# A change to a kernel

A Trainium2 kernel in Tile for eight cores. Each change is traced through the code before it is run; then its result is given, and at the end why.

## The inputs

From the reference program:

~~~python
D_MODEL = 1024
BATCH = 1
SEQ = 256
DEPTH = 2
GRID_W = 64
CTX_LEN = 256
HEAD_DIM = D_MODEL // 16
N_ATT_HEADS = 6
N_ATT_KV = 2
N_NA_HEADS = 4
N_RET_HEADS = 6
ATT_Q = N_ATT_HEADS * HEAD_DIM
ATT_KV = N_ATT_KV * HEAD_DIM
NA_W = N_NA_HEADS * HEAD_DIM
RET_W = N_RET_HEADS * HEAD_DIM
MIX_W = ATT_Q + NA_W + RET_W
IN_COLS = ATT_Q + 2 * ATT_KV + 3 * NA_W + 4 * RET_W
Q_BLOCK = 128
NA_WIN_ROWS = 8
NA_WIN_COLS = 16
RET_CHUNK = 128
ROPE_THETA = 10000.0
N_EXPERTS = 16
N_EXPERT_GROUPS = 4
TOP_GROUPS = 1
TOP_K = 2
D_EXPERT = 512
EPS = 1e-6
NEG_INF = -1e30
kernel_name = 'hybrid_diffusion_trunk'
_drawn_inputs = setup_float32
def setup_float32(seed: int = 0) -> dict:
    key = jax.random.key(0)
    ks = jax.random.split(key, 21)
    nrm = jax.random.normal
    f = jnp.float32
    sd = D_MODEL ** -0.5
    decay_init = jnp.log(2.0 ** (5.0 + jnp.arange(N_RET_HEADS, dtype=f)) - 1.0)
    return {
        'x': nrm(ks[0], (BATCH, SEQ, D_MODEL), f),
        'c': nrm(ks[1], (BATCH, D_MODEL), f),
        'ctx': nrm(ks[2], (BATCH, CTX_LEN, D_MODEL), f),
        'c_ctx': nrm(ks[3], (D_MODEL,), f),
        'w_ada': nrm(ks[4], (DEPTH, D_MODEL, 6 * D_MODEL), f) * (0.5 * sd),
        'b_ada': 0.02 * nrm(ks[5], (DEPTH, 6 * D_MODEL), f),
        'norm1_g': 1.0 + 0.02 * nrm(ks[6], (DEPTH, D_MODEL), f),
        'norm2_g': 1.0 + 0.02 * nrm(ks[7], (DEPTH, D_MODEL), f),
        'w_in': nrm(ks[8], (DEPTH, D_MODEL, IN_COLS), f) * sd,
        'q_norm_g': 1.0 + 0.02 * nrm(ks[9], (DEPTH, HEAD_DIM), f),
        'k_norm_g': 1.0 + 0.02 * nrm(ks[10], (DEPTH, HEAD_DIM), f),
        'na_rpb': 0.1 * nrm(ks[11], (DEPTH, N_NA_HEADS, 2 * NA_WIN_ROWS - 1, 2 * NA_WIN_COLS - 1), f),
        'ret_decay': decay_init[None, None, :] + 0.05 * nrm(ks[12], (DEPTH, 2, N_RET_HEADS), f),
        'mix_g': 1.0 + 0.02 * nrm(ks[13], (DEPTH, MIX_W), f),
        'w_out': nrm(ks[14], (DEPTH, MIX_W, D_MODEL), f) * MIX_W ** -0.5,
        'w_router': nrm(ks[15], (D_MODEL, N_EXPERTS), f) * sd,
        'b_router': 0.01 * nrm(ks[16], (N_EXPERTS,), f),
        'w_exp1': nrm(ks[17], (DEPTH, N_EXPERTS, D_MODEL, D_EXPERT), f) * sd,
        'w_exp3': nrm(ks[18], (DEPTH, N_EXPERTS, D_MODEL, D_EXPERT), f) * sd,
        'w_exp2': nrm(ks[19], (DEPTH, N_EXPERTS, D_EXPERT, D_MODEL), f) * D_EXPERT ** -0.5,
        'final_g': 1.0 + 0.02 * nrm(ks[20], (D_MODEL,), f),
    }
def setup_float32(seed=0):
    import zlib
    import numpy as np
    out = dict(_drawn_inputs(seed))
    spreads = {}
    factors = {'q_norm_g': 8.0, 'k_norm_g': 8.0, 'na_rpb': 2.988, 'mix_g': 2.745, 'final_g': 2.939}
    for name, (base, spread) in spreads.items():
        noise = np.random.default_rng([zlib.crc32(name.encode()), seed]).standard_normal(out[name].shape)
        drawn = base * np.exp(spread * noise) if base else spread * noise
        out[name] = __import__('jax').numpy.asarray(drawn.astype(out[name].dtype))
    for name, factor in factors.items():
        out[name] = (out[name] * factor).astype(out[name].dtype)
    return out
def setup_inputs():
    return {k: jnp.asarray(v).astype(jnp.bfloat16) for k, v in setup_float32(0).items()}
~~~

## The kernel

This version passes the check below. Parts that the changes do not touch are left out, as marked.

~~~python
import contextlib
import numpy as np
import ml_dtypes
from concourse import bass, mybir
from concourse.expressions_rust import smin, smax
F32 = mybir.dt.float32
BF = mybir.dt.bfloat16
FR = mybir.dt.float32r
F16 = mybir.dt.float16
I32 = mybir.dt.int32
AF = mybir.ActivationFunctionType
OP = mybir.AluOpType
AX = mybir.AxisListType
GROUPS = [list(range(8))]
CORES = ("core_a", "core_b", "hbm")
EPS = 1e-6
NEG = -1e30
def input_shard_spec():
    return {
        "mix_g": (None, CORES),
        "w_exp1": (None, CORES, None, None),
        "w_exp3": (None, CORES, None, None),
        "w_exp2": (None, CORES, None, None),
    }
def _consts():
# ... lines 26 to 34 left out
    cs = np.clip(col - 8, 0, 48)
    ok = (col[None] >= cs[:, None]) & (col[None] < cs[:, None] + 16)
    m = np.where(ok, 0.0, NEG).T
    mask = np.tile(m, (2, 1))
    J = np.zeros((128, 8))
    for rho in range(7):
        J[10 - rho, rho] = 1
    E = np.zeros((128, 192))
    for t in range(31):
        E[t, t + 48] = E[32 + t, t + 112] = 1
    iota = np.tile(np.arange(128), (128, 1))
    ums = []
    for T in (64, 32):
        U = np.zeros((128, 128))
# ... lines 49 to 54 left out
    row, colp = np.floor(t / 64), t % 64
    inv = (np.float32(10000.0) ** (-np.arange(16, dtype=np.float32) / 16)).astype(np.float32)
    C = np.zeros((128, 256), np.float32)
    S = np.zeros((128, 256), np.float32)
# ... lines 59 to 63 left out
    cf = np.concatenate([C, S], 1).astype(np.float32)
    p = np.arange(128)[:, None]
    q = np.arange(256)[None]
    df, db, mf, mb = [], [], [], []
    for kc in range(2):
# ... lines 69 to 77 left out
def kernel(tc, ins, outs):
# ... lines 79 to 97 left out
    with es:
        ET = mybir.EngineType
# ... lines 100 to 106 left out
        def ps(tag, shape=(128, 512), dt=F32, bufs=None):
            return pp.tile(list(shape), dt, name=tag, tag=tag, bufs=bufs)
        chain = []
        def bulk(out, in_):
            d = nc.sync.dma_start(out=out, in_=in_)
            if len(chain) >= 2:
                tc.add_manual_dep(d.ins, chain[-2].ins.name,
                                  mybir.DependencyInfo(mybir.DependencyClass.Sync, mybir.DependencyReason.DATA),
                                  reason="paced weight stream")
            chain.append(d)
        def hold_bulk(ins):
            chain.extend([ins, ins])
        r128 = lambda ap: ap.rearrange("(c p) -> c p", p=128)
        rowsA = cp.tile([16, 128], BF, name="rowsA")
        nc.scalar.dma_start(out=rowsA[0:8, :], in_=r128(ins["c"][0, :]))
        nc.sync.dma_start(out=rowsA[8:16, :], in_=r128(ins["c_ctx"][:]))
        cb = cp.tile([128, 1032], BF, name="cb")
# ... lines 124 to 130 left out
        xf = ap_.tile([128, 4, 1024], BF, name="xf", tag="big8a")
        nc.sync.dma_start(out=xf[:, 0:2, :], in_=ins["x"][0, :, :].rearrange("(b p) d -> p b d", p=128))
        nc.sync.dma_start(out=xf[:, 2:4, :], in_=ins["ctx"][0, :, :].rearrange("(b p) d -> p b d", p=128))
        rowsB = cp.tile([64, 128], BF, name="rowsB")
# ... lines 135 to 146 left out
        def load_ada(l, ms):
            if l not in w_ada:
                w_ada[l] = wp.tile([128, 6, 8, 128], BF, name="w_ada", tag="w_ada")
            src = ins["w_ada"][l, :, :].rearrange("(k p) (m c) -> p m k c", p=128, c=1024)
            for m in ms:
                bulk(w_ada[l][:, m, :, :], src[:, m, :, bass.ds(pid * 128, 128)])
        w_in, w_stage, w_out, w1, w3, w2 = [], [], [], [], [], []
        def load_win(l, gate):
            if not gate:
                if l == 0:
                    w_stage.append(ep.tile([128, 4, 8, 128], BF, name="w_stage", tag="H"))
            ws = w_stage[l]
            W = ins["w_in"][l, :, :].rearrange("(k p) c -> p k c", p=128)
# ... lines 160 to 167 left out
        def convert_win(l, parts):
            if len(w_in) == l:
                w_in.append(wp.tile([128, 4, 8, 128], FR, name="w_in", tag="w_in"))
            for i in parts:
                nc.gpsimd.tensor_copy(w_in[l][:, i, :, :], w_stage[l][:, i, :, :])
        def load_wout(l):
            wo = wp.tile([128, 8, 1024], BF, name="w_out", tag="w_out")
            src = ins["w_out"][l, :, :].rearrange("(k p) c -> p k c", p=128)
            for i in range(4):
                bulk(wo[:, 2 * i : 2 * i + 2, :], src[:, 2 * i : 2 * i + 2, :])
            w_out.append(wo)
        def load_experts(l, es_=(0, 1)):
            if 0 in es_:
                w1.append([]); w3.append([]); w2.append([])
            a1, a3, a2 = w1[l], w3[l], w2[l]
            for e in es_:
                for nm, lst, K in (("w_exp1", a1, 8), ("w_exp3", a3, 8), ("w_exp2", a2, 4)):
                    t1 = wp.tile([128, K, 4096 // K], BF, name=f"{nm}_{e}", tag=f"{nm}_{e}")
                    src = ins[nm][l, e, :, :].rearrange("(k p) c -> p k c", p=128)
                    for i in range(2):
                        ks = slice(i * K // 2, (i + 1) * K // 2)
                        bulk(t1[:, ks, :], src[:, ks, :])
                    lst.append(t1)
        load_ada(0, (0, 1))
        load_win(0, False)
        xs = ap_.tile([64, 1024], BF, name="xs", tag="kT")
        nc.sync.dma_start(out=cb[:, 384:1032], in_=cbd[:, 384:1032])
        nc.sync.dma_start(out=xs[0:32, :], in_=ins["x"][0, bass.ds(pid * 32, 32), :])
        nc.sync.dma_start(out=xs[32:64, :], in_=ins["ctx"][0, bass.ds(pid * 32, 32), :])
        load_win(0, True)
        cf = cp.tile([128, 512], F32, name="cf")
        bulk(cf[:], cfd[:, :])
        c16 = cp.tile([128, 3072], F16, name="c16")
# ... lines 201 to 204 left out
        rd_bf = cp.tile([128, 2, 2, 2], BF, name="rd_bf")
# ... lines 206 to 209 left out
        rpb_sb = cp.tile([15, 2, 2, 64], BF, name="rpb_sb")
# ... lines 211 to 216 left out
        wr_bf = cp.tile([128, 8, 16], BF, name="wr_bf")
        br_bf = cp.tile([64, 16], BF, name="br_bf")
        def load_router():
            nc.gpsimd.dma_start(out=wr_bf[:], in_=ins["w_router"][:, :].rearrange("(k p) e -> p k e", p=128))
            nc.gpsimd.dma_start(out=br_bf[:], in_=ins["b_router"][:].unsqueeze(0).broadcast_to([64, 16]))
        nc.scalar.preload_act_table_set("natural_log_exp_and_others")
        epst = cp.tile([128, 3], F32, name="epst")
# ... lines 224 to 226 left out
        fr_c = cp.tile([128, 640], FR, name="fr_c")
        onesf = cp.tile([128, 128], F32, name="onesf")
        nc.vector.memset(onesf[:], 1.0 / 1024)
        ones_bf = cp.tile([128, 128], BF, name="ones_bf")
        nc.vector.memset(ones_bf[:], 1.0)
        wn_f = ap_.tile([128, 2, 128], F32, name="wn_f", tag="rot1")
# ... lines 233 to 241 left out
        vpad = ap_.tile([128, 4, 2, 128], FR, name="vpad")
        wr = cp.tile([128, 8, 16], F32, name="wr")
        br = cp.tile([64, 16], F32, name="br")
        mods = {}
        cols = cp.tile([128, 80], F32, name="cols")
        s4 = cp.tile([128, 8, 4], BF, name="s4")
        def mod_matmul(l, ms):
            pm = ps("S", (128, len(ms), 4), bufs=2)
            for i, m in enumerate(ms):
                for k in range(8):
                    nc.tensor.matmul(pm[:, i, :], w_ada[l][:, m, k, :], s4[:, k, :], start=(k == 0), stop=(k == 7))
            return pm
        def mod_mine(l, ms, pm):
            n = len(ms)
            b0 = 56 + 6 * l + ms[0]
            mm = mod_tiles[l, ms[0]]
            nc.vector.tensor_reduce(mm[:], pm[:].rearrange("p m (v h) -> p m v h", h=2), axis=AX.X, op=OP.add)
            nc.vector.tensor_add(mm[:], mm[:], cols[:, b0 : b0 + n].unsqueeze(2).broadcast_to([128, n, 2]))
        def mod_alloc(l, ms):
            n = len(ms)
            mod_tiles[l, ms[0]] = cp.tile([128, n, 2], F32, name=f"mod_mine{l}{ms[0]}")
            return cp.tile([128, 8, 2 * n], F32, name=f"mod_all{l}{ms[0]}")
        def mod_send(cc, sem, l, ms, ma):
            mm = mod_tiles[l, ms[0]]
            inc = cc.remote_dma_broadcast_einops(ma[:], mm[:].rearrange("p m v -> p (m v)"), remote_sem=sem, repeat="R p f -> S p R f")
            def wait():
                cc.wait_inc(sem, inc, acquire=[ma[:]])
                md = mods.setdefault(l, {})
                for i, m in enumerate(ms):
                    md[("sh1", "sc1", "gt1", "sh2", "sc2", "gt2")[m]] = ma[:, :, 2 * i : 2 * i + 2]
            return wait
        xch = contextlib.ExitStack()
        es.enter_context(xch)
        def open_exchange(sems, *bufs):
            xch.close()
            return xch.enter_context(tc.collective(replica_groups=GROUPS, shared_outs=[b[:] for b in bufs], sems=sems))
        mod_tiles = {}
        def mod_coef(l, i):
            cA = cp.tile([128, 8, 2], F32, name=f"coef{l}{i}")
            g = cols[:, 16 + 16 * i + 8 * l : 24 + 16 * i + 8 * l].unsqueeze(2).broadcast_to([128, 8, 2])
            nc.vector.scalar_tensor_tensor(cA[:], mods[l][("sc1", "sc2")[i]], 1.0, g, op0=OP.add, op1=OP.mult)
            mods[l][("A1", "A2")[i]] = cA[:]
        def bc(v, n, sl=slice(0, 8)):
            k = sl.stop - sl.start
            return v[:, sl, 0:n].unsqueeze(3).broadcast_to([128, k, n, 32])
        def tok(t):
            return t.rearrange("p c (v j) -> p c v j", j=32)
        ssq = cp.tile([128, 4], F32, name="ssq")
        rhl = cp.tile([128, 4, 2], F32, name="rhl")
        rb = cp.tile([128, 4], BF, name="rb")
        junk = ap_.tile([128, 2, 1024], BF, name="junk", tag="big8b")
        Dx = ap_.tile([128, 8, 128], BF, name="Dx", tag="gs")
        tmp = cp.tile([128, 2, 8], F32, name="silu_t")
        cv = cols[:, 0:16].rearrange("p (v c) -> p v c", v=2)
        s4v = s4[:].rearrange("p c (v h) -> p v c h", h=2)
        def square_row(b, eng):
            if eng == "act":
                nc.scalar.activation(junk[:, 1, :], xf[:, b, :], AF.Square, accum_out=ssq[:, b : b + 1])
            else:
                nc.vector.scalar_tensor_tensor(junk[:, 0, :], xf[:, b, :], 1.0, xf[:, b, :], op0=OP.mult, op1=OP.mult, accum_out=ssq[:, b : b + 1])
        def rstd_diag(v):
            sl = slice(2 * v, 2 * v + 2)
            nc.scalar.activation(ssq[:, sl], ssq[:, sl], AF.Ln, bias=epst[:, 0:1], scale=1.0 / 1024)
            nc.scalar.activation(ssq[:, sl], ssq[:, sl], AF.Exp, scale=-0.5)
            nc.vector.tensor_copy(rb[:, sl], ssq[:, sl])
            nc.vector.tensor_copy(rhl[:, sl, 0], rb[:, sl])
            nc.vector.tensor_sub(rhl[:, sl, 1], ssq[:, sl], rhl[:, sl, 0])
            nc.vector.tensor_mul(Dx[:, 4 * v : 4 * v + 4, :], ident.unsqueeze(1).broadcast_to([128, 4, 128]),
                                 rhl[:, sl, :].rearrange("p b h -> p (b h)").unsqueeze(2).broadcast_to([128, 4, 128]))
        def warm(n):
            wps = ps("o", (128, 384))
            for _ in range(n):
                nc.tensor.matmul(wps[:], ident, cb[:, 0:384], start=True, stop=True)
        def first_mod():
            pr_a = ps("S", (128, 16), BF, bufs=2)
# ... lines 317 to 321 left out
            square_row(1, "act")
            nc.vector.tensor_scalar(tmp[:], tmp[:], 1.0, None, op0=OP.add)
            nc.vector.reciprocal(tmp[:], tmp[:])
            nc.vector.tensor_mul(tmp[:], tmp[:], cv)
# ... lines 326 to 343 left out
        G0 = ep.tile([128, 8, 2, 8, 32], FR, name="G", tag="G")
        xnT = G0[:].rearrange("p c v r j -> p c v (r j)")
        def normalised(v, p):
            pn = ps("A", (128, 2, 256), bufs=4)
            for i in range(2):
                c = 2 * p + i
                for b in range(2):
                    for h in range(2):
                        nc.tensor.matmul(pn[:, i, b * 128 : b * 128 + 128], xf[:, 2 * v + b, c * 128 : c * 128 + 128],
                                         Dx[:, 4 * v + 2 * b + h, :], start=(i == 0 and b == 0 and h == 0), stop=(h == 1), skip_group_check=True)
            return pn
        pxn = {}
        for p in range(4):
# ... lines 357 to 360 left out
            for c in (2 * p, 2 * p + 1):
                for v in range(2):
# ... lines 363 to 366 left out
                    else:
                        nc.vector.tensor_scalar(xnT[:, c, v, :], i_, a_, b_, op0=OP.mult, op1=OP.add)
        x = sp.tile([128, 8, 64], F32, name="xT")
        pxt = ps("S", (128, 8, 64), BF, bufs=2)
        for c in range(8):
            nc.tensor.transpose(pxt[:, c, :], xs[:, c * 128 : (c + 1) * 128], ident[0:64, 0:64])
        nc.scalar.copy(x[:], pxt[:])
        lg = cp.tile([128, 2, 2, 2], F32, name="lg")
        lt = cp.tile([128, 2, 2, 2], F32, name="lt")
# ... lines 376 to 379 left out
        biasT = [cp.tile([128, 2, 2, 256], BF, name=f"biasT{l}") for l in range(2)]
        def na_rows():
            nc.gpsimd.tensor_copy(rpb_sb[:, :, :, 32:63], rpb_sb[:, :, :, 0:31])
            p1 = ps("A", (63, 4, 8), bufs=4)
            for i in range(4):
                nc.tensor.matmul(p1[:, i, :], rpb_sb[:, i // 2, i % 2, 0:63], Jc, start=True, stop=True)
            s1 = cp.tile([63, 4, 6], BF, name="na_s1")
            nc.vector.tensor_copy(s1[0:32, :, :], p1[0:32, :, 1:7])
            nc.vector.tensor_copy(s1[32:63, :, :], p1[32:63, :, 0:6])
            return s1
        def na_tables(s1):
            for b in range(4):
                pb = ps("A", (128, 16, 4, 8), bufs=4)
                for i in range(16):
                    q = b * 16 + i
                    nc.tensor.matmul(pb[:, i, :, 0:6], Ec[:, 63 - q : 191 - q], s1[:], start=True, stop=True, skip_group_check=True)
                warm(2)
                for l in range(2):
# ... lines 398 to 403 left out
        def ret_table(l):
            M = ap_.tile([128, 4, 2, 256], F32, name="retM", tag="big8a")
            tb = ap_.tile([128, 4, 256], F32, name="ret_tb", tag="big8b")
# ... lines 407 to 417 left out
        def attention(role, l, nv, G, ysend, arm_mod):
# ... lines 419 to 422 left out
            A = lambda shape=(128, 512): ps("A", shape, bufs=4)
            S_ = lambda shape=(128, 512): ps("S", shape, bufs=2)
            if l == 0:
                for h in range(2):
                    pad = vpad[:, :, h, 64 - 64 * h : 128 - 64 * h]
                    nc.gpsimd.tensor_scalar(pad, ident[:, 0:64].unsqueeze(1).broadcast_to([128, 4, 64]), 0.0, 1.0 if soft else 0.0, op0=OP.mult, op1=OP.add)
            if role == "ret":
                M = ret_table(l)
            pq, pk = S_(), S_()
            for c in range(8):
                nc.tensor.matmul(pq[:, 0:nq], wi[:, 0, c, :], hv[:, c, 0:nv, :], start=(c == 0), stop=(c == 7))
                nc.tensor.matmul(pk[:], wi[:, 1, c, :], hv[:, c, :, :], start=(c == 0), stop=(c == 7))
            pv = A((128, 4, 128))
            def vproj(kc):
                v, r0 = divmod(kc, 2)
                for c in range(8):
                    nc.tensor.matmul(pv[:, kc, :], hv[:, c, v, r0 * 128 : r0 * 128 + 128], wi[:, 2, c, :], start=(c == 0), stop=(c == 7))
            def vstore():
                nc.scalar.copy(vpad[:, :, 0, 0:64], pv[:, :, 0:64])
                nc.scalar.copy(vpad[:, :, 1, 64:128], pv[:, :, 64:128])
            qT = ap_.tile([128, 512], FR, name="qT", tag="qT")
            kT = ap_.tile([128, 512], FR, name="kT", tag="kT")
            if role == "att":
                z = [(pq, nq, qT, cols[:, 70 + l : 71 + l]), (pk, 512, kT, cols[:, 72 + l : 73 + l])]
                sqs, rstds, pmss = [], [], []
                for i, (p, w, dst, g) in enumerate(z):
                    sq = ap_.tile([128, 512], FR, name="asq", tag=("asq", "osq")[i])
# ... lines 450 to 452 left out
                for i, (p, w, dst, g) in enumerate(z):
                    pms = A()
                    nc.tensor.matmul(pms[:, 0:w], blk_r, sqs[i][:, 0:w], start=True, stop=True)
                    rstd = ap_.tile([128, 512], F32, name="arstd", tag=("arstd", "big8b")[i])
                    nc.scalar.activation(rstd[:, 0:w], pms[:, 0:w], AF.Ln, bias=epst[:, 0:1])
# ... lines 458 to 461 left out
                qn = ap_.tile([128, 2, 256], FR, name="qn", tag="qn")
                rot = ap_.tile([128, 2, 256], F32, name="rot", tag="gs")
                t1 = ap_.tile([128, 2, 256], F32, name="rot1", tag="big8a")
                prot = A((128, 2, 256))
                for i, (p, w, dst, g) in enumerate(z):
                    nc.vector.scalar_tensor_tensor(qn[:, i, :], p[:, 0:256], g, rstds[i][:, 0:256], op0=OP.mult, op1=OP.mult)
                    nc.tensor.matmul(prot[:, i, :], swap_r, qn[:, i, :], start=(i == 0), stop=True, skip_group_check=True)
                    if w > 256:
                        nc.vector.scalar_tensor_tensor(dst[:, 256:512], p[:, 256:512], g, rstds[i][:, 256:512], op0=OP.mult, op1=OP.mult)
# ... lines 471 to 476 left out
            else:
                nc.scalar.mul(qT[:, 0:nq], pq[:, 0:nq], 0.125)
                if role == "na":
                    nc.scalar.copy(kT[:], pk[:])
                else:
                    nc.vector.tensor_copy(kT[:], pk[:])
                vproj(0)
                if role == "na" and l == 0:
                    s1 = na_rows()
                for kc in range(1, 4):
                    vproj(kc)
                vstore()
                if role == "na" and l == 0:
                    na_tables(s1)
            if role == "ret":
# ... lines 492 to 494 left out
                gs = ap_.tile([128, 512], F32, name="gs", tag="gs")
# ... lines 496 to 499 left out
            def smax_mm(v, h, alloc):
                hp = slice(64 * h, 64 * h + 64)
                tiles = [alloc((128, 2, 256))] if v else [alloc(), alloc()]
                for qc in range(2):
                    q0 = v * 256 + qc * 128
                    if v:
                        nc.tensor.matmul(tiles[0][:, qc, :], qT[hp, q0 : q0 + 128], kT[hp, 256:512], start=True, stop=True, skip_group_check=True)
                    elif role == "att":
                        nc.tensor.matmul(tiles[qc][:], qT[hp, q0 : q0 + 128], kT[hp, :], start=True, stop=True)
                    else:
                        t = tiles[qc]
                        nc.tensor.matmul(t[:], qT[hp, q0 : q0 + 128], kT[hp, :], start=True, stop=False, skip_group_check=True)
                        for kc in range(2):
                            nc.tensor.matmul(t[:, kc * 128 : kc * 128 + 128], biasT[l][:, kc, h, qc * 128 : qc * 128 + 128],
                                             ident, start=False, stop=True, skip_group_check=True)
                return tiles
            def smax_red(tiles):
                negm = ap_.tile([128, 2], F32, name="negm", tag="negm", bufs=2)
                if len(tiles) == 1:
                    nc.vector.tensor_reduce(negm[:], tiles[0][:], axis=AX.X, op=OP.max, negate=True)
                else:
                    for qc in range(2):
                        nc.vector.tensor_reduce(negm[:, qc : qc + 1], tiles[qc][:], axis=AX.X, op=OP.max, negate=True)
                D = ap_.tile([128, 2, 128], BF, name="D", tag="D", bufs=4)
                nc.vector.tensor_mul(D[:], ident.unsqueeze(1).broadcast_to([128, 2, 128]), negm[:].unsqueeze(2).broadcast_to([128, 2, 128]))
                return D
            def st_mm(v, h, k2):
                hp = slice(64 * h, 64 * h + 64)
                pT = A((128, 2, 256))
                for i in range(2):
                    kc = k2 + i
                    nc.tensor.matmul(pT[:, i, :], kT[hp, kc * 128 : kc * 128 + 128], qT[hp, v * 256 : v * 256 + 256],
                                     start=i == 0, stop=not soft, skip_group_check=True)
                if role == "na" and v == 0 and k2 == 0:
                    nc.tensor.matmul(pT[:], ident, biasT[l][:, :, h, :], start=False, stop=False, skip_group_check=True)
                return pT
            def weights_(v, h, k2, pT, D):
                P = ap_.tile([128, 2, 256], FR, name="P", tag="P", bufs=3)
                if soft:
                    nc.tensor.matmul(pT[:], ones_bf[:], D[:].rearrange("p a b -> p (a b)").unsqueeze(1).broadcast_to([128, 2, 256]),
                                     start=False, stop=True, skip_group_check=True)
                    nc.scalar.activation(P[:], pT[:], AF.Exp)
                else:
                    mk = k2 if v == 0 else k2 - 2
                    nc.vector.tensor_mul(P[:], pT[:], M[:, mk : mk + 2, h, :])
                return P
            def pv_mm(v, h, k2, P):
                t = po[h] if soft else po[0]
                last = (k2 == 2) and (soft or h == 1)
                for i in range(2):
                    nc.tensor.matmul(t[:, v * 256 : v * 256 + 256], vpad[:, k2 + i, h, :], P[:, i, :],
                                     start=id(t) not in started, stop=last and i == 1, skip_group_check=True)
                    started.add(id(t))
            y = ap_.tile([128, 512], F32, name="y", tag="qn")
            osq = [ap_.tile([128, 2, 256], FR, name="osq", tag=t) for t in ("osq", "asq")]
            r_ = ap_.tile([128, 512], F32, name="hrstd", tag="arstd")
            def norm_sq(v):
                for h in range(len(po)):
                    nc.scalar.activation(osq[v][:, h, :], po[h][:, v * 256 : v * 256 + 256], AF.Square)
            def norm_a(v):
                qs = slice(v * 256, v * 256 + 256)
                pms = A()
                if soft:
                    for h in range(2):
                        nc.tensor.matmul(pms[:, 0:256], wnorm_r[h], osq[v][:, h, :], start=h == 0, stop=h == 1)
                    nc.scalar.activation(r_[:, qs], pms[:, 0:256], AF.Ln)
                else:
                    nc.tensor.matmul(pms[:, 0:256], blk_r, osq[v][:, 0, :], start=True, stop=True)
                    nc.scalar.activation(r_[:, qs], pms[:, 0:256], AF.Ln, bias=epst[:, 0:1])
                nc.scalar.activation(r_[:, qs], r_[:, qs], AF.Exp, scale=-0.5)
            def norm_b(v):
                qs = slice(v * 256, v * 256 + 256)
                g = cols[:, 68 + l : 69 + l]
                if soft:
                    for h in range(2):
                        hp = slice(64 * h, 64 * h + 64)
                        nc.vector.scalar_tensor_tensor(y[hp, qs], po[h][hp, qs], g[hp, :], r_[hp, qs], op0=OP.mult, op1=OP.mult)
                else:
                    nc.vector.tensor_mul(r_[:, qs], r_[:, qs], gs[:, qs])
                    nc.vector.scalar_tensor_tensor(y[:, qs], po[0][:, qs], g, r_[:, qs], op0=OP.mult, op1=OP.mult)
                yv = y[:, qs].rearrange("p (s j) -> p s j", j=32)
                nc.scalar.copy(ysend[:, :, v, 0, :], yv)
                nc.vector.tensor_sub(ysend[:, :, v, 1, :], yv, ysend[:, :, v, 0, :])
            D, T_, P = {}, {}, {}
            if nv == 2:
                if soft:
                    m1_ = [smax_mm(1, h, S_) for h in range(2)]
                    m0_ = smax_mm(0, 0, A)
                    for h in range(2):
                        D[1, h] = smax_red(m1_[h])
                    D[0, 0] = smax_red(m0_)
                for h in range(2):
                    T_[1, h] = st_mm(1, h, 2)
                for h in range(2):
                    P[1, h] = weights_(1, h, 2, T_[1, h], D.get((1, h)))
                if soft:
                    D[0, 1] = smax_red(smax_mm(0, 1, S_))
                for k2 in (0, 2):
                    T_[0, 0, k2] = st_mm(0, 0, k2)
                for h in range(2):
                    pv_mm(1, h, 2, P[1, h])
            else:
                if soft:
                    D[0, 0] = smax_red(smax_mm(0, 0, S_))
                for k2 in (0, 2):
                    T_[0, 0, k2] = st_mm(0, 0, k2)
                if soft:
                    D[0, 1] = smax_red(smax_mm(0, 1, S_))
            for k2 in (0, 2):
                P[0, 0, k2] = weights_(0, 0, k2, T_[0, 0, k2], D.get((0, 0)))
            if nv == 2:
                norm_sq(1)
            for k2 in (0, 2):
                T_[0, 1, k2] = st_mm(0, 1, k2)
            if nv == 2:
                norm_a(1)
            P[0, 1, 0] = weights_(0, 1, 0, T_[0, 1, 0], D.get((0, 1)))
            for k2 in (0, 2):
                pv_mm(0, 0, k2, P[0, 0, k2])
            P[0, 1, 2] = weights_(0, 1, 2, T_[0, 1, 2], D.get((0, 1)))
            for k2 in (0, 2):
                pv_mm(0, 1, k2, P[0, 1, k2])
            if nv == 2:
                norm_b(1)
                arm_mod()
            norm_sq(0)
            norm_a(0)
            norm_b(0)
        msk = {}
        def moe(l, T, H, gr, msend, after_select):
            mask = sp.tile([T, 8, 2], BF, name="mask", tag="mask")
            nc.vector.tensor_scalar(mask[:], gr[:], 0.0, None, op0=OP.is_gt)
            warm(10)
            ppos = ps("l", (128, 9, 2))
            nc.tensor.matmul(ppos[:, 1:9, :], ones_bf[0:T, :], mask[:, 0:1, :].broadcast_to([T, 8, 2]), start=True, stop=False, skip_group_check=True)
            nc.tensor.matmul(ppos[:, 0:8, :], Ums[T], mask[:], start=False, stop=False, skip_group_check=True)
            for R in range(1, 8):
                nc.tensor.matmul(ppos[:, R + 1 : 9, :], ones_bf[0:T, :], mask[:, R : R + 1, :].broadcast_to([T, 8 - R, 2]),
                                 start=False, stop=(R == 7), skip_group_check=True)
            posf = sp.tile([128, 9, 2], F32, name="posf", tag="posf")
            nc.vector.tensor_scalar(posf[:], ppos[:], 512.0, None, op0=OP.add)
            nc.vector.tensor_scalar(posf[:, 8, :], ppos[:, 8, :], 0.0, None, op0=OP.add)
            ghl = sp.tile([T, 8, 2, 2], BF, name="ghl", tag="ghl")
            nc.gpsimd.tensor_copy(ghl[:, :, :, 0], gr[:])
            nc.gpsimd.tensor_sub(ghl[:, :, :, 1], gr[:], ghl[:, :, :, 0])
            cnt = sp.tile([128, 2], I32, name="cnt", tag="cnt")
            msk[l] = (posf, ghl)
            nc.vector.tensor_reduce(cnt[:, 0:1], posf[:, 8, :], axis=AX.X, op=OP.max)
            nc.vector.tensor_scalar(cnt[:, 1:2], cnt[:, 0:1], 65, None, op0=OP.subtract)
            nc.vector.tensor_scalar(cnt[:, 1:2], cnt[:, 1:2], 6, None, op0=OP.arith_shift_right)
            moe_pass(l, T, H, msend, after_select)
            return cnt
        def moe_pass(l, T, H, msend, after_select):
            posf, ghl = msk[l]
            nh = 128 // T
            cq = 8 // nh
            N = 8 * T
            big = ap_.tile([128, 2, 2048], BF, name="selhg", tag="big8a")
            Sel = big[:, 0, :].rearrange("p (r e s) -> p r e s", r=8, e=2)
            hgT = big[:, 1, :].rearrange("p (c e s) -> p c e s", c=8, e=2)
            pos = posf[:, 0:8, :]
            for R in range(8):
                for e in range(2):
                    eng = nc.gpsimd if (2 * R + e) % 8 in (3, 6) else nc.vector
                    eng.tensor_scalar(Sel[:, R, e, :], iota_b, pos[:, R, e : e + 1], None, op0=OP.is_equal)
            warm(4)
            def gather(tiles):
                for ci in range(2):
                    for R in range(8):
                        for q, c0, t in tiles:
                            c = c0 + ci
                            nc.tensor.matmul(t[:, ci, :], H[q * T : q * T + T, R, c * 128 : c * 128 + 128],
                                             Sel[q * T : q * T + T, R, :, :].rearrange("p e s -> p (e s)"),
                                             start=(ci == 0 and R == 0), stop=(R == 7), skip_group_check=True)
                for i, (q, c0, t) in enumerate(tiles):
                    ch = q * cq + c0
                    eng = nc.vector.tensor_copy if i % 2 else nc.scalar.copy
                    eng(hgT[:, ch : ch + 2, :, :].rearrange("p c e s -> p c (e s)"), t[:])
            gt = lambda tag: ps(tag, (128, 2, 256), bufs={"A": 4, "S": 2}[tag])
            if nh == 2:
                for cp in range(2):
                    gather([(0, 2 * cp, gt("A")), (1, 2 * cp, gt("S"))])
            else:
                gather([(0, 0, gt("A")), (1, 0, gt("S")), (2, 0, gt("A")), (3, 0, gt("S"))])
            acts = []
            for e in range(2):
                pf = []
                for w, tag in ((w1, "A"), (w3, "S")):
                    t = ps(tag, (128, 4, 128), bufs={"A": 4, "S": 2}[tag])
                    for hc in range(4):
                        for c in range(8):
                            nc.tensor.matmul(t[:, hc, :], w[l][e][:, c, hc * 128 : hc * 128 + 128], hgT[:, c, e, :], start=(c == 0), stop=(c == 7))
                    pf.append(t)
                s_ = ap_.tile([128, 4, 128], F32, name="s_", tag="P", bufs=3)
                nc.scalar.activation(s_[:], pf[0][:], AF.Silu)
                a_ = ap_.tile([128, 4, 128], BF, name=f"act{e}", tag=("qT", "kT")[e])
                nc.vector.tensor_mul(a_[:], s_[:], pf[1][:])
                acts.append(a_)
            pg = ps("o", (128, 2, 2))
            for e in range(2):
                for R in range(8):
                    nc.tensor.matmul(pg[:, e, :], Sel[0:T, R, e, :], ghl[:, R, e, :], start=(R == 0), stop=(R == 7))
            gcol = sp.tile([128, 2], F32, name="gcol", tag="gcol")
            nc.vector.tensor_reduce(gcol[:], pg[:], axis=AX.X, op=OP.add)
            pst = ps("l", (128, 2, N), BF)
            for e in range(2):
                for R in range(8):
                    nc.tensor.transpose(pst[:, e, R * T : R * T + T], Sel[0:T, R, e, :], ident[0:T, 0:T])
            SelT = ap_.tile([128, 2, N], BF, name="SelT", tag="asq")
            nc.scalar.copy(SelT[:], pst[:])
            y2 = []
            for e in range(2):
                y = ap_.tile([128, 1024], BF, name=f"y2_{e}", tag=("arstd", "qn")[e])
                for hf in range(2):
                    py = ps("A", bufs=4)
                    for hc in range(4):
                        nc.tensor.matmul(py[:], acts[e][:, hc, :], w2[l][e][:, hc, hf * 512 : hf * 512 + 512], start=(hc == 0), stop=(hc == 3))
                    if hf:
                        nc.vector.tensor_scalar(y[:, 512:1024], py[:], gcol[:, e : e + 1], None, op0=OP.mult)
                    else:
                        nc.scalar.activation(y[:, 0:512], py[:], AF.Copy, scale=gcol[:, e : e + 1])
                y2.append(y)
            after_select()
            for d in range(8):
                po2 = ps("A", bufs=4)
                for e in range(2):
                    nc.tensor.matmul(po2[:, 0:N], y2[e][:, d * 128 : d * 128 + 128], SelT[:, e, :], start=(e == 0), stop=(e == 1))
                o_ = msend[:, d // 4, :, (d % 4) * T : (d % 4) * T + T]
                i_ = po2[:, 0:N].rearrange("p (s t) -> p s t", t=T)
                if d % 2:
                    nc.vector.tensor_copy(o_, i_)
                else:
                    nc.scalar.copy(o_, i_)
        def moe_over(l, T, H, msend):
            posf, ghl = msk[l]
            nh = 128 // T
            F = 1024 // nh
            N = 8 * T
            pos = posf[:, 0:8, :]
            nc.vector.tensor_scalar(pos, pos, -64.0, None, op0=OP.add)
            big = ap_.tile([128, 4, 1024], BF, name="selo", tag="big8a")
            Sel = big[:, 0, :].rearrange("p (r s) -> p r s", r=8)
            hg, hgT, y = big[:, 1, :], big[:, 2, :].rearrange("p (c s) -> p c s", c=8), big[:, 3, :]
            A = lambda shape=(128, 512), dt=F32: ps("A", shape, dt, bufs=4)
            S_ = lambda shape=(128, 512), dt=F32: ps("S", shape, dt, bufs=2)
            halves = (slice(0, 64), slice(64, 128))
            for R in range(8):
                for e in range(2):
                    nc.vector.tensor_scalar(Sel[:, R, halves[e]], iota_b[:, 0:64], pos[:, R, e : e + 1], None, op0=OP.is_equal)
            pgt = [A() for _ in range(2)]
            for R in range(8):
                for q in range(nh):
                    f = q * F
                    nc.tensor.matmul(pgt[f // 512][:, f % 512 : f % 512 + F], Sel[q * T : q * T + T, R, :], H[q * T : q * T + T, R, :],
                                     start=(R == 0 and f % 512 == 0), stop=(R == 7), skip_group_check=True)
            nc.vector.tensor_copy(hg[:, 0:512], pgt[0][:])
            nc.scalar.copy(hg[:, 512:1024], pgt[1][:])
            pt = S_((128, 8, 128), BF)
            for c in range(8):
                nc.tensor.transpose(pt[:, c, :], hg[:, c * 128 : c * 128 + 128], ident)
            nc.scalar.copy(hgT, pt[:])
            s_ = ap_.tile([128, 512], F32, name="so", tag="P", bufs=3)
            a_ = ap_.tile([128, 512], BF, name="acto", tag="qT")
            for e in range(2):
                p1, p3 = A(), S_()
                for t, w in ((p1, w1), (p3, w3)):
                    for c in range(8):
                        nc.tensor.matmul(t[:], hgT[:, c, :], w[l][e][:, c, :], start=(c == 0), stop=(c == 7))
                hp = halves[e]
                nc.scalar.activation(s_[hp, :], p1[hp, :], AF.Silu)
                nc.vector.tensor_mul(a_[hp, :], s_[hp, :], p3[hp, :])
            pat = A((128, 4, 128), BF)
            for hc in range(4):
                nc.tensor.transpose(pat[:, hc, :], a_[:, hc * 128 : hc * 128 + 128], ident)
            aT = ap_.tile([128, 4, 128], BF, name="actoT", tag="kT")
            nc.scalar.copy(aT[:], pat[:])
            pg = ps("o", (128, 2, 2))
            pst = ps("l", (128, N), BF)
            for R in range(8):
                nc.tensor.matmul(pg[:].rearrange("p e h -> p (e h)"), Sel[0:T, R, :], ghl[:, R, :, :].rearrange("p e h -> p (e h)"), start=(R == 0), stop=(R == 7))
                nc.tensor.transpose(pst[:, R * T : R * T + T], Sel[0:T, R, :], ident[0:T, 0:T])
            gcol = sp.tile([128, 2], F32, name="gcol", tag="gcol")
            nc.vector.tensor_reduce(gcol[:], pg[:], axis=AX.X, op=OP.add)
            SelT = ap_.tile([128, N], BF, name="SelTo", tag="asq")
            nc.scalar.copy(SelT[:], pst[:])
            for e in range(2):
                hp = halves[e]
                for hf in range(2):
                    py = A()
                    for hc in range(4):
                        nc.tensor.matmul(py[:], aT[:, hc, :], w2[l][e][:, hc, hf * 512 : hf * 512 + 512], start=(hc == 0), stop=(hc == 3))
                    nc.vector.tensor_scalar(y[hp, hf * 512 : hf * 512 + 512], py[hp, :], gcol[hp, e : e + 1], None, op0=OP.mult)
            for d in range(8):
                po2 = A()
                nc.tensor.matmul(po2[:, 0:N], y[:, d * 128 : d * 128 + 128], SelT[:], start=True, stop=True)
                o_ = msend[:, d // 4, :, (d % 4) * T : (d % 4) * T + T]
                nc.vector.tensor_add(o_, po2[:, 0:N].rearrange("p (s t) -> p s t", t=T), o_)
        for l in range(2):
            nv = 2 if l == 0 else 1
            T = 32 * nv
            md = mods[l]
            if l == 0:
                G = G0
            else:
                hm = sp.tile([128, 8, 64], FR, name="hm", tag="hm")
                xa1 = sp.tile([128, 8, 64], F32, name="xa1", tag="xa")
                sq1 = sp.tile([128, 8, 64], FR, name="sq1", tag="sq")
                for b in range(2):
                    sl = slice(4 * b, 4 * b + 4)
                    nc.scalar.activation(sq1[:, sl, :], x[:, sl, :], AF.Square)
                    nc.vector.tensor_mul(tok(xa1[:, sl, :]), tok(x[:, sl, :]), bc(md["A1"], 2, sl))
                pr = ps("S", (128, 64), bufs=2)
                for c in range(8):
                    nc.tensor.matmul(pr[:], ones1024_r, sq1[:, c, :], start=(c == 0), stop=(c == 7))
                rs = sp.tile([128, 64], F32, name="rs", tag="rs")
                nc.scalar.activation(rs[:], pr[:], AF.Ln, bias=epst[:, 0:1])
                nc.scalar.activation(rs[:], rs[:], AF.Exp, scale=-0.5)
                for b in range(2):
                    sl = slice(4 * b, 4 * b + 4)
                    nc.vector.tensor_mul(xa1[:, sl, :], xa1[:, sl, :], rs[:].unsqueeze(1).broadcast_to([128, 4, 64]))
                    nc.vector.tensor_add(tok(hm[:, sl, :]), tok(xa1[:, sl, :]), bc(md["sh1"], 2, sl))
                warm(14)
                for p in range(4):
                    sl = slice(2 * p, 2 * p + 2)
                    inc = cc.remote_dma_broadcast_einops(G[:, sl, :, :, :].rearrange("p c v r j -> p (c v) r j"),
                                                         hm[:, sl, :].rearrange("p c (v j) -> p (c v) j", j=32),
                                                         remote_sem=cc.sems[p], repeat="R p m j -> S p m R j")
                for p in range(4):
                    cc.wait_inc(cc.sems[p], inc, acquire=[G[:, 2 * p : 2 * p + 2, :, :, :]])
                hold_bulk(cc.last_trigger)
                load_experts(1)
            ysend = ep.tile([128, 8, nv, 2, 32], BF, name="ysend", tag="ysend")
            def arm_mod():
                if l == 0:
                    mod_mine(0, (2, 3, 4, 5), mod_matmul(0, (2, 3, 4, 5)))
            def arms():
                run = lambda role: attention(role, l, nv, G, ysend[:], arm_mod)
                if l == 0:
                    with tc.If(na > 0) as c1:
# ... lines 839 to 852 left out
            if l == 0:
                ma = mod_alloc(0, (2, 3, 4, 5))
                yr = ep.tile([128, 8, nv, 2, 32], BF, name="yr", tag="yr")
# ... lines 856 to 866 left out
            shb = sp.tile([128, 8, T], F32, name="shb", tag="shb")
            nc.gpsimd.tensor_copy(tok(shb[:]), bc(mods[l]["sh2"], nv))
            H = ep.tile([128, 8, 8 * T], BF, name="H", tag="H")
            gr = ep.tile([T, 8, 2], F32, name="gr", tag="gr")
            if l == 0:
                shared = ep.tile([128, 2, 4096], BF, name="wst_mr", tag="G")
# ... lines 873 to 876 left out
            else:
                mr = ep.tile([128, 2, 8, 4 * T], BF, name="mr", tag="G")
                fr = wp.tile([32, 8, 1024], BF, name="fr", tag="w_in")
# ... lines 880 to 885 left out
            x1 = sp.tile([128, 8, T], F32, name="x1", tag=f"x1_{l}")
            xa = sp.tile([128, 8, T], F32, name="xa", tag="xa")
            sq = sp.tile([128, 8, T], FR, name="sq", tag="sq")
            for b in range(2):
                pw = ps("A", (128, 4, T), bufs=4)
                for m in range(4):
                    d = b * 4 + m
                    for r in range(8):
                        for hl in range(2):
                            nc.tensor.matmul(pw[:, m, :], w_out[l][:, r, d * 128 : d * 128 + 128], yr[:, r, :, hl, :],
                                             start=(r == 0 and hl == 0), stop=(r == 7 and hl == 1))
                sl = slice(b * 4, b * 4 + 4)
                ta = sp.tile([128, 4, T], F32, name="ta", tag="ta", bufs=2)
# ... lines 899 to 905 left out
            lgc = sp.tile([T, 16], F32, name="lgc", tag="lgc")
# ... lines 907 to 910 left out
            rs = sp.tile([128, T], F32, name="rs", tag="rs")
# ... lines 912 to 916 left out
            prt = ps("o", (T, 1))
            nc.tensor.matmul(prt[:], rs[0:1, :], onesf[0:1, 0:1], start=True, stop=True)
            nh = 128 // T
            cq = 8 // nh
            hb = sp.tile([128, cq, nh, T], BF, name="hb", tag="hb")
            xh = sp.tile([128, 8, T], F32, name="xh", tag="hm")
            nc.vector.tensor_mul(xh[:], xa[:], rs[:].unsqueeze(1).broadcast_to([128, 8, T]))
            for q in range(nh):
                sl = slice(q * cq, q * cq + cq)
                nc.vector.tensor_add(hb[:, :, q, :].rearrange("p c (v j) -> p c v j", j=32), tok(xh[:, sl, :]), bc(md["sh2"], nv, sl))
            pth = ps("A", (128, cq, 128), BF, bufs=4)
            for c in range(cq):
                nc.tensor.transpose(pth[:, c, :], hb[:, c, :, :].rearrange("p q t -> p (q t)"), ident)
            h2b = ep.tile([128, cq * 128], BF, name="h2b", tag="ysend")
            nc.scalar.copy(h2b[:], pth[:].rearrange("p c d -> p (c d)"))
            inc = cc.remote_dma_broadcast_einops(H[:], h2b[:], remote_sem=cc.sems[0], repeat="R p f -> S p R f")
            cc.wait_inc(cc.sems[0], inc, acquire=[H[:]])
            rt = lambda nm, shp: sp.tile(shp, F32, name=nm, tag=nm)
            rst = rt("rst", [T, 1])
            nc.vector.tensor_scalar(rst[:], prt[:], 1024.0, None, op0=OP.mult)
            lgt = rt("lgt", [T, 16]); nm = rt("nm", [T, 1]); e = rt("e", [T, 4, 4]); eq = rt("eq", [T, 4, 4])
            m1 = rt("m1", [T, 4]); m2 = rt("m2", [T, 4]); gsc = rt("gsc", [T, 4]); gmx = rt("gmx", [T, 1])
            nc.vector.scalar_tensor_tensor(lgt[:], plg[:], rst[:], lgc[:], op0=OP.mult, op1=OP.add)
            nc.vector.tensor_reduce(nm[:], lgt[:], axis=AX.X, op=OP.max, negate=True)
            nc.scalar.activation(e[:].rearrange("p a b -> p (a b)"), lgt[:], AF.Exp, bias=nm[:])
            nc.scalar.preload_act_table_set("silu_and_others")
            nc.vector.tensor_reduce(m1[:], e[:], axis=AX.X, op=OP.max)
            nc.vector.tensor_tensor(eq[:], e[:], m1[:].unsqueeze(2).broadcast_to([T, 4, 4]), op=OP.is_ge)
            nc.vector.scalar_tensor_tensor(eq[:], eq[:], -4.0, e[:], op0=OP.mult, op1=OP.add)
            nc.vector.tensor_reduce(m2[:], eq[:], axis=AX.X, op=OP.max)
            nc.vector.tensor_add(gsc[:], m1[:], m2[:])
# ... lines 948 to 952 left out
            gsend = ep.tile([T, 8, 2], F32, name="gsend", tag="gsend")
# ... lines 954 to 956 left out
            if l == 0:
                hold_bulk(cc.last_trigger)
                load_win(1, False)
                load_win(1, True)
                load_ada(1, range(6))
                load_wout(1)
            msend = ap_.tile([128, 2, 8, 4 * T], BF, name="msend", tag="big8b")
            def prepare_next():
                if l == 0:
                    convert_win(1, range(4))
                    mod_mine(1, range(6), mod_matmul(1, range(6)))
                    mod_send(cc, cc.sems[4], 1, tuple(range(6)), ma)()
# ... lines 969 to 972 left out
            with tc.If(nc.values_load(cnt[0:1, 0:1], min_val=0, max_val=512) > 128):
                nc.vector.tensor_scalar(msk[l][0][:, 0:8, :], msk[l][0][:, 0:8, :], -64.0, None, op0=OP.add)
                with tc.For_i(0, nc.values_load(cnt[0:1, 1:2], min_val=0, max_val=6), 1):
                    moe_over(l, T, H, msend)
# ... lines 977 to 980 left out
            if l == 0:
                G = ep.tile([128, 8, 2, 8, 32], FR, name="G", tag="G")
                yr = ep.tile([128, 8, 1, 2, 32], BF, name="yr", tag="yr")
                cc = open_exchange(5, G, yr)
            nc.scalar.preload_act_table_set("natural_log_exp_and_others")
            xn = sp.tile([128, 8, T], F32, name="xn", tag=f"xn{l}")
            for b in range(2):
                pm_ = ps("A", (128, 4, T), bufs=4)
# ... lines 989 to 991 left out
                tb = sp.tile([128, 4, T], F32, name="tb", tag="ta", bufs=2)
# ... lines 993 to 995 left out
        sqf = sp.tile([128, 8, 32], FR, name="sqf", tag="sq")
        fo = sp.tile([128, 8, 32], F32, name="fo", tag="xa")
# ... lines 998 to 1004 left out
        rs = sp.tile([128, 32], F32, name="rsf", tag="rs")
        nc.scalar.activation(rs[:], pr[:], AF.Ln, bias=epst[:, 0:1])
        nc.scalar.activation(rs[:], rs[:], AF.Exp, scale=-0.5)
        fob = sp.tile([128, 8, 32], BF, name="fob")
# ... lines 1009 to 1012 left out
        fs = ep.tile([32, 1024], BF, name="fs")
# ... lines 1014 to 1019 left out
~~~

## The check

Each version is built for the chip and then run in the instruction-level simulator with its race detector on. The run must end, and the outputs must be finite and agree with the reference within bounds. A version can fail by a data race, a semaphore race, a deadlock, NaN or inf, wrong values, a read of memory that it has not written, or a refusal by the build. The simulator fills memory that was never written with NaN and refuses most reads of bytes that still belong to an earlier tile. Tile gives a tile its slot at its first write; tiles of one tag take their slots in the order in which the code first writes them, while other ready work may be reordered; a deadlock over slots is found when the kernel is built.

## Change 1, to the kernel above

~~~diff
--- before.py
+++ after.py
@@ -637,8 +637,8 @@
                 nc.tensor.matmul(ppos[:, R + 1 : 9, :], ones_bf[0:T, :], mask[:, R : R + 1, :].broadcast_to([T, 8 - R, 2]),
                                  start=False, stop=(R == 7), skip_group_check=True)
             posf = sp.tile([128, 9, 2], F32, name="posf", tag="posf")
-            nc.vector.tensor_scalar(posf[:], ppos[:], 512.0, None, op0=OP.add)
-            nc.vector.tensor_scalar(posf[:, 8, :], ppos[:, 8, :], 0.0, None, op0=OP.add)
+            nc.vector.tensor_scalar(posf[:], ppos[:], 704.0, None, op0=OP.add)
+            nc.vector.tensor_scalar(posf[:, 8, :], ppos[:, 8, :], 192.0, None, op0=OP.add)
             ghl = sp.tile([T, 8, 2, 2], BF, name="ghl", tag="ghl")
             nc.gpsimd.tensor_copy(ghl[:, :, :, 0], gr[:])
             nc.gpsimd.tensor_sub(ghl[:, :, :, 1], gr[:], ghl[:, :, :, 0])
~~~

### Trace

1. The diff has one hunk, in `moe`, with two lines.
   - `posf[:]` becomes `ppos + 704` instead of `ppos + 512`. It reads the one PSUM tile of tag "l" and writes `posf` [128,9,2] F32.
   - `posf[:, 8, :]` becomes `ppos + 192` instead of `+ 0`. Same tiles, index 8.
   - No tag, shape, semaphore or engine changes. Both are VectorE immediates with one PSUM input into SBUF, which is legal.

2. First line. `Sel` in `moe_pass` is `is_equal` of `iota_b` with `pos`, and iota runs 0..127. The body building `Ums[T]` is left out in `_consts`. The passing code's `+512` must bring a selected token to its rank r, and an unselected one out of range. So a selected token now holds r+192 and an unselected one at least 704. The first pass therefore selects nothing at all. Does that lose every expert output?

3. Second line feeds the count. `cnt[0] = max(c)+192` with c the larger expert count, and `cnt[1] = (c+192-65) >> 6 = (c+127) >> 6`. The test `values_load(cnt[0:1, 0:1]) > 128` is now true for every c, so the overflow body always runs. Trips are 2 for c = 1, 2 for c = 64, 3 for c = 65 and 128, 4 for c = 129. That is ceil(c/64)+1. For c = 0 the count is 1, and nothing is owed.

4. Running the loop. Inside the `If`, `-64` gives r+128. Trip 1 of `moe_over` subtracts 64: r+64, matched against `iota_b[:, 0:64]`, so no token. Trip 2 gives r, so ranks 0..63 match. Trip 3 gives r-64, so ranks 64..127. The last trip covers ranks up to c-1. Ranks already done are negative and never match. The suspicion of step 2 closes on `moe_over(l, T, H, msend)`: every token is served once, by the second path.

5. Unselected tokens hold at least 704, then 640, then 640-64n. With n = 6, the bound on the loop, that is 256, above 63. The bounds `max_val=512` and `max_val=6` both need c at most 320. Layer 0 has 512 tokens with two of sixteen experts each, a mean of 64; layer 1 has a mean of 32. The actual routing is not printed, but 320 is five times the mean.

6. Empty first pass. `Sel` is zero, so `hgT`, Silu of it, `gcol`, `SelT` and `po2` are finite zeros. The loop over `d` writes all of `msend`, d//4 and d%4 covering every column. Hence the later `tensor_add(o_, po2..., o_)` reads written bytes.

7. `moe_over` body, l = 0, T = 64. Both e write `Sel` halves 0:64 and 64:128. `hg` is filled by two 512-column copies. `s_` and `a_` are written on partitions 0..63 and 64..127 before the transposes. `y` gets both halves and both `hf`. `gcol[hp, e]` picks each expert's own rows, and `pst` has N = 512 bf16, 1 KiB, within one bank. No byte is read unwritten. bf16 rounding is as in the first path, with one further add when a token's two experts fall in different trips.

8. Tags in the body: A, S, o, l in PSUM, and big8a, P, qT, kT, asq, gcol in SBUF, all traced in the old build too, since the `If` was always there. No new slot demand arises, and a slot cycle would have shown in that build.

9. Accumulation flags at l = 1, T = 32, nh = 4, F = 256. `pgt[0]` takes q = 0 at columns 0..255 with start, then q = 1 at 256..511 without start. The Trainium skill, "PSUM — Partial Sum Buffer", says a starting matmul clears the whole bank's bits, so q = 1 at R = 0 overwrites and later R add. The sums are right.

10. The same lines use `Sel[q * T : q * T + T]`, so q = 0 and q = 1 are row tiles at partitions 0 and 32 writing one bank. The same page warns that different row tiles must not write one bank at once and that software must keep them apart. `moe_pass` gives each q its own tile; `moe_over` at l = 1 does not. This is a real hazard on silicon, now reached because the branch always runs. Against it, matmuls issue from one queue, and "TensorE: Matmul & The Clock Gate" says they start and complete in program order. That does not remove the overlap. Whether the simulator's detector reports a pair on the same engine cannot be settled from the printed lines.

11. Weighing: the offsets agree with each other, 192 being three blocks of 64, one taken before the loop, one by an empty trip, and the third aligning rank 0. Values should come out right. The riskiest new access is the l = 1 `pgt` pair of row tiles; next is the read-add on `msend`, closed by step 6. The forecast is a pass, with the bank conflict as the leading alternative.

Verdict before the run: it passes the check (chance of passing: 69 in 100).

### Result

The version failed with a data race.

~~~text
concourse.bass_interp.WorkerRaceCondition: Worker process crashed during simulation: 1 (exit code 1), 2 (exit code 1), 3 (exit code 1), 4 (exit code 1), 5 (exit code 1), 6 (exit code 1), 7 (exit code 1), 8 (exit code 1)
Worker 1 raised bass_rust.PsumBankConflict: PSUM bank conflict (core 0): PE WRITE(A_3234) and the earlier PE WRITE(A_3234) both use PSUM bank 3, partitions 0-31, and nothing orders them: the earlier instruction is PE instruction #2914 and engine PE is only synchronized with PE instructions through #2912. PSUM collision: two Tensor Engine matmuls from different row tiles (stationary operands at SBUF partitions 0 and 32, tiling mode 32x128) write the same PSUM bank quadrant (partitions 0-127 and 0-127) without ordering. The PE array runs different row tiles of one tiling mode concurrently; on tr [cut]
Prior Instruction I-3236 :  PE Matmult out=[dt.float32@A_3234_set:[[512, 128], [1, 256]]] in=[dt.bfloat16@H_2584_set:[[2048, 32], [1, 256]], dt.bfloat16@selo_3217_set:[[4096, 32], [1, 128]]] start_tensor_calc=True stop_tensor_calc=False tile_size=(32, 128) tile_position=(0, 0) ldweights=False  layer=timed_kernel
Current Instruction I-3237 :  PE Matmult out=[dt.float32@A_3234_set+256:[[512, 128], [1, 256]]] in=[dt.bfloat16@H_2584_set+65536:[[2048, 32], [1, 256]], dt.bfloat16@selo_3217_set+131072:[[4096, 32], [1, 128]]] start_tensor_calc=False stop_tensor_calc=False tile_size=(32, 128) tile_position=(32, 0) ldweights=False  layer=timed_kernel
Prior Instruction Traceback:
File "kernel.py", line 976, in kernel
moe_over(l, T, H, msend)
File "kernel.py", line 753, in moe_over
nc.tensor.matmul(pgt[f // 512][:, f % 512 : f % 512 + F], Sel[q * T : q * T + T, R, :], H[q * T : q * T + T, R, :],
~~~

## Trying a fix

Step 10's hazard is the fault: I-3236 (q = 0, position (0, 0)) and I-3237 (q = 1, position (32, 0), columns +256) both write `A_3234`, bank 3. `pgt[1]` repeats it for q = 2 and 3. Each row tile needs its own PSUM tile, as in `moe_pass`.

~~~diff
--- before.py
+++ after.py
@@ -747,12 +747,12 @@
                 for e in range(2):
                     nc.vector.tensor_scalar(Sel[:, R, halves[e]], iota_b[:, 0:64], pos[:, R, e : e + 1], None, op0=OP.is_equal)
-            pgt = [A() for _ in range(2)]
+            pgt = [A() for _ in range(nh)]
             for R in range(8):
                 for q in range(nh):
-                    f = q * F
-                    nc.tensor.matmul(pgt[f // 512][:, f % 512 : f % 512 + F], Sel[q * T : q * T + T, R, :], H[q * T : q * T + T, R, :],
-                                     start=(R == 0 and f % 512 == 0), stop=(R == 7), skip_group_check=True)
-            nc.vector.tensor_copy(hg[:, 0:512], pgt[0][:])
-            nc.scalar.copy(hg[:, 512:1024], pgt[1][:])
+                    nc.tensor.matmul(pgt[q][:, 0:F], Sel[q * T : q * T + T, R, :], H[q * T : q * T + T, R, :],
+                                     start=(R == 0), stop=(R == 7), skip_group_check=True)
+            for q in range(nh):
+                eng = nc.scalar.copy if q % 2 else nc.vector.tensor_copy
+                eng(hg[:, q * F : q * F + F], pgt[q][:, 0:F])
             pt = S_((128, 8, 128), BF)
             for c in range(8):
~~~

Four row tiles now use four banks at layer 1; layer 0 still uses two. Tag A has exactly four slots, the body holds no other A tile then, and all four are copied out before `p1` asks for one. Each bank starts its own group, and the copies fill all 1024 columns of `hg`. The remaining risk is a later fault in the overflow path that this one hid, or the extra bf16 rounding; both look small. Chance of passing: 87 in 100.

The patched version passed the check.

The run confirms that one PSUM tile per row tile closes the conflict, and that no other fault shows on this check with 704 and 192 kept; the patched version was not run on a chip. The patch cures the fault by giving the row tiles separate banks, not by ordering them. Of the change it gives up nothing, but at layer 1 the gather now fills all four slots of tag A instead of two.

## Why change 1 failed

The deciding rule is in the message and in the Trainium skill's PSUM page: different row tiles may not write one bank at the same time, and software must order them. The same lines stand in the kernel before the change. There `cnt` is the plain count, and the `> 128` test leaves the body off unless an expert count passes 128, which likely never happened at layer 1. A chip would be harmed: the page measures error 1004 from 4 fp32 columns up, and here there are 256.

The trace in hindsight. Step 11 went wrong. Step 10 had found the pair, called it "a real hazard on silicon, now reached because the branch always runs", and left only the detector's view open: "cannot be settled from the printed lines". Step 11 then forecast a pass with the conflict as "leading alternative".

The check runs with the race detector on, and the page puts the ordering on software, so an unordered pair should have decided the verdict. The counterweight in step 10, program order of matmuls, gives no protection, as that step itself grants: the TensorE page runs matmuls of distinct row groups concurrently, starting about 4 ns apart. Step 10 also left out q = 2 and q = 3, which shared `pgt[1]` in the same way. Step 9's "The sums are right" holds only if the two row tiles' writes land one after the other, which nothing ensured.

The counts of steps 3 and 4 recompute correctly, and the patched version keeps the 704 and 192 and passes, so the offset arithmetic held for these inputs.

To carry over. When a change makes a rarely taken branch run always, check its matmuls at each layer's T: stationary operands in different row groups are different row tiles, and two of them of one tiling mode that write one PSUM bank and quadrant need separate PSUM tiles or a real order between the writes. Issue order on the TensorE queue does not keep two such row tiles apart in one bank.
